# A change to a kernel

A Trainium2 kernel in Tile for eight cores. Each change is traced through the code before it is run; then its result is given, and at the end why.

## The inputs

From the reference program:

~~~python
D_MODEL = 2048
BATCH = 1
SEQ = 256
DEPTH = 2
N_A_LAYERS = DEPTH // 2
N_B_LAYERS = DEPTH - N_A_LAYERS
CONV_WIDTH = 31
CONV_DIM = D_MODEL
HEAD_DIM = 128
N_HEADS = D_MODEL // HEAD_DIM
ATTN_DIM = N_HEADS * HEAD_DIM
DILATED_GROUPS = ((128, 1), (512, 4), (2048, 16))
N_GROUPS = len(DILATED_GROUPS)
BLOCK = 128
N_BUCKETS = 32
MAX_EXACT = N_BUCKETS // 2
MAX_DISTANCE = 2048
EPS = 1e-6
kernel_name = "yoco_conformer_dilated_hybrid"
_drawn_inputs = setup_float32
def setup_float32(seed: int = 0) -> dict:
    key = jax.random.key(0)
    ks = jax.random.split(key, 16)
    f32 = jnp.float32
    D, E = D_MODEL, CONV_DIM
    nrm = lambda k, shape, scale: jax.random.normal(k, shape, f32) * scale
    return {
        "x": nrm(ks[0], (BATCH, SEQ, D), 1.0),
        "a_norm": 1.0 + nrm(ks[1], (N_A_LAYERS, D), 0.02),
        "a_w_in": nrm(ks[2], (N_A_LAYERS, D, 3 * E), D ** -0.5),
        "a_conv_w": nrm(ks[3], (N_A_LAYERS, CONV_WIDTH, E), CONV_WIDTH ** -0.5),
        "a_conv_b": nrm(ks[4], (N_A_LAYERS, E), 0.02),
        "a_ln_g": 1.0 + nrm(ks[5], (N_A_LAYERS, E), 0.02),
        "a_ln_b": nrm(ks[6], (N_A_LAYERS, E), 0.02),
        "a_w_out": nrm(ks[7], (N_A_LAYERS, E, D), E ** -0.5),
        "kv_norm": 1.0 + nrm(ks[8], (D,), 0.02),
        "w_kv": nrm(ks[9], (D, 2 * N_GROUPS * ATTN_DIM), D ** -0.5),
        "b_norm": 1.0 + nrm(ks[10], (N_B_LAYERS, D), 0.02),
        "b_w_in": nrm(ks[11], (N_B_LAYERS, D, (N_GROUPS + 1) * ATTN_DIM), D ** -0.5),
        "b_w_out": nrm(ks[12], (N_B_LAYERS, ATTN_DIM, D), ATTN_DIM ** -0.5),
        "rel_bias": nrm(ks[13], (N_BUCKETS, N_HEADS), 0.2),
        "final_norm": 1.0 + nrm(ks[14], (D,), 0.02),
    }
def setup_float32(seed=0):
    import zlib
    import numpy as np
    out = dict(_drawn_inputs(seed))
    spreads = {}
    factors = {'a_norm': 5.271,
     'a_conv_b': 3.67,
     'a_ln_g': 6.616,
     'a_ln_b': 7.917,
     'kv_norm': 8.0,
     'b_norm': 8.0,
     'rel_bias': 3.376,
     'final_norm': 2.785}
    for name, (base, spread) in spreads.items():
        noise = np.random.default_rng([zlib.crc32(name.encode()), seed]).standard_normal(out[name].shape)
        drawn = base * np.exp(spread * noise) if base else spread * noise
        out[name] = __import__('jax').numpy.asarray(drawn.astype(out[name].dtype))
    for name, factor in factors.items():
        out[name] = (out[name] * factor).astype(out[name].dtype)
    return out
def setup_inputs():
    return {k: jnp.asarray(v).astype(jnp.bfloat16) for k, v in setup_float32(0).items()}
~~~

## The kernel

This version passes the check below. Parts that the changes do not touch are left out, as marked.

~~~python
import math
import ml_dtypes
import numpy as np
from concourse import bass, mybir
BF = mybir.dt.bfloat16
HF = mybir.dt.float16
F32 = mybir.dt.float32
ACT = mybir.ActivationFunctionType
ALU = mybir.AluOpType
AX = mybir.AxisListType
ENG = mybir.EngineType
D = 2048
S = 256
KT = 16
TAPS = 31
PAD = TAPS - 1
EPS = 1e-6
HD = 128
NG = 3
NEG = -1.0e30
GROUP = [list(range(8))]
ALL = ("core_a", "core_b", "hbm")
# ... lines 23 to 35 left out
def _bucket(d):
    if d < 16:
        return d
    v = np.float32(math.log(d / 16.0) / math.log(2048 / 16) * 16)
    return min(16 + int(v), 31)
def _tables():
    onehot = np.zeros((32, 384), np.float32)
    mask = np.zeros((2, NG, 384), np.float32)
    for x in range(384):
        d = 255 - x
        if d >= 0:
            onehot[_bucket(d), x] = 1.0
        for g, (win, dil) in enumerate(((128, 1), (512, 4), (2048, 16))):
            ok = d >= 0 and d % dil == 0 and d // dil <= win // dil
            mask[:, g, x] = 0.0 if ok else NEG
    return onehot, mask
def kernel(tc, ins, outs):
# ... lines 53 to 57 left out
    with (
        tc.tile_pool(name="cst", bufs=1) as cst,
        tc.tile_pool(name="wts", bufs=8) as wts,
        tc.tile_pool(name="act", bufs=1) as sb,
        tc.tile_pool(name="tmp", bufs=2) as tmp,
        tc.tile_pool(name="drm", bufs=1, space=bass.MemoryType.DRAM) as drm,
        tc.tile_pool(name="ps", bufs=3, space=bass.MemoryType.PSUM) as ps,
        tc.tile_pool(name="psb", bufs=2, space=bass.MemoryType.PSUM) as psb,
        tc.tile_pool(name="pso", bufs=1, space=bass.MemoryType.PSUM) as pso,
    ):
        st_all = sb.tile([8, 2, 256], F32, name="st_all")
        y_all = sb.tile([128, 2, 8, 2, 128], HF, name="y_all")
        ss_all = sb.tile([8, 2, 128], F32, name="ss_all")
        xk_all = sb.tile([128, 2, 8, 2, 128], HF, name="xk_all")
        xb_all = sb.tile([128, 2, 8, 2, 128], HF, name="xb_all")
        o_all = y_all
        f_all = xk_all[:].rearrange("p h r c f -> p h r (c f)").bitcast(BF)
        fs_all = sb.tile([128, 2, 8, 1], F32, name="fs_all")
# ... lines 76 to 82 left out
        ):
            sems = list(cc.sems)
            def bcast(out_ap, in_ap, pattern):
                sem = sems.pop(0)
                inc = cc.remote_dma_broadcast_einops(out_ap, in_ap, remote_sem=sem, repeat=pattern)
                trig = cc.last_trigger
                cc.wait_inc(sem, inc, acquire=[out_ap])
                return trig
            def after(inst, dep):
                tc.add_manual_dep(
                    inst.ins,
                    dep.ins.name,
                    mybir.DependencyInfo(mybir.DependencyClass.Sync, mybir.DependencyReason.DATA),
                    reason="dma pacing",
                )
            nc.scalar.preload_act_table_set("natural_log_exp_and_others")
            x_d = ins["x"].rearrange("o (t p) d -> p (o t) d", p=128)
            xin = [tmp.tile([128, D], BF, tag="xs", bufs=3, name="xin%d" % h) for h in range(2)]
            for q in range(2):
                nc.sync.dma_start(out=xin[0][:, q * 1024:(q + 1) * 1024], in_=x_d[:, 0, q * 1024:(q + 1) * 1024])
            rows_p = cst.tile([16, 128], BF, name="rows_p")
            nc.vector.memset(rows_p[:], 0.0)
            rows = cst.tile([16, 128], BF, name="rows")
            rows_c = cst.tile([64, 128], BF, name="rows_c")
            nc.sync.dma_start(out=rows[0:16, :], in_=ins["a_norm"][0, :].rearrange("(k p) -> k p", p=128))
            nc.sync.dma_start(out=rows_c[0:31, :], in_=ins["a_conv_w"][0, :, 0:128])
            nc.sync.dma_start(out=rows_c[31:62, :], in_=ins["a_conv_w"][0, :, 128:256])
            pid = nc.sync.partition_id()
            def wload(name, view, parts=2, dep=None):
                t = wts.tile([128, KT, 256], BF, tag="w", name=name)
                v = view.rearrange("(k p) e -> p k e", p=128)
                n = KT // parts
                for i in range(parts):
                    di = nc.sync.dma_start(out=t[:, i * n:(i + 1) * n, :], in_=v[:, i * n:(i + 1) * n, :])
                    if dep is not None:
                        after(di, dep)
                return t
            def colsl(w, part):
                return w[:, bass.ds(pid * 256 + part * D, 256)]
            a_w = ins["a_w_in"][0]
            w_b = wload("w_b", colsl(a_w, 1))
            for q in range(2):
                nc.sync.dma_start(out=xin[1][:, q * 1024:(q + 1) * 1024], in_=x_d[:, 1, q * 1024:(q + 1) * 1024])
            w_a = wload("w_a", colsl(a_w, 0))
            for i, nm in enumerate(("a_conv_b", "a_ln_g", "a_ln_b", "kv_norm", "b_norm")):
                v = ins[nm][0, :] if nm != "kv_norm" else ins[nm][:]
                nc.sync.dma_start(out=rows_p[2 * i:2 + 2 * i, :], in_=v.rearrange("(k p) -> k p", p=128))
            w_z = wload("w_z", colsl(a_w, 2))
            g = nc.gpsimd
            idf = cst.tile([128, 128], F32, name="idf")
            g.memset(idf[:], 1.0)
            g.affine_select(
                out=idf[:], in_=idf[:], compare_op=ALU.is_equal, fill=0.0, base=0, pattern=[[-1, 128]], channel_multiplier=1
            )
            idb = cst.tile([128, 128], BF, name="idb")
            g.tensor_copy(idb[:], idf[:])
            xr = sb.tile([128, 2, 256], BF, name="xr")
            nc.sync.dma_start(out=xr[:], in_=ins["x"][:, :, bass.ds(pid * 256, 256)].rearrange("o (t p) d -> p (o t) d", p=128))
            oh = cst.tile([32, 384], BF, name="oh")
            nc.sync.dma_start(out=oh[:], in_=oh_d[:, :])
            rb = cst.tile([32, 2], BF, name="rb")
            nc.sync.dma_start(out=rb[:], in_=ins["rel_bias"][:, :])
            mk = cst.tile([2 * NG, 384], F32, name="mk")
            nc.sync.dma_start(out=mk[:], in_=mask_d.rearrange("a b f -> (a b) f"))
            gf = cst.tile([128, 256], BF, name="gf")
            nc.sync.dma_start(out=gf[:], in_=ins["final_norm"][:].partition_broadcast(128))
            jrev = cst.tile([128, 128], BF, name="jrev")
            nc.sync.dma_start(out=jrev[:], in_=jrev_d[:, :])
            w_oa = wload("w_oa", ins["a_w_out"][0])
            wz_t = cst.tile([128, 512], BF, name="wz_t")
            nc.vector.memset(wz_t[:], 0.0)
            epsb = cst.tile([128, 1], F32, name="epsb")
            nc.vector.memset(epsb[:], EPS)
            mean_c = cst.tile([128, 1], BF, name="mean_c")
            nc.vector.memset(mean_c[:], 1.0 / D)
            mean_h = cst.tile([128, 1], HF, name="mean_h")
            nc.vector.memset(mean_h[:], 1.0 / D)
            ones8 = cst.tile([8, 128], F32, name="ones8")
            nc.vector.memset(ones8[:], 1.0)
            onesf = cst.tile([128, 128], F32, name="onesf")
            nc.vector.memset(onesf[:], 1.0)
            sc_bc = sb.tile([128, 2, 256], F32, name="sc_bc")
            sci_tok = sb.tile([128, 2], F32, name="sci_tok")
            pw = pso.tile([128, 512], F32, tag="po", name="pw")
            for i in range(9):
                nc.tensor.matmul(pw[:], wz_t[:, 0:128], wz_t[:], start=True, stop=True)
            def rstd_from(out, ms, tmp_tile):
                nc.scalar.activation(tmp_tile, ms, ACT.Ln, bias=epsb[:], scale=1.0)
                nc.scalar.activation(out, tmp_tile, ACT.Exp, scale=-0.5)
            def sg1(e, in_, **kw):
                nc.scalar.activation(e, in_, ACT.Exp, scale=-1.0, **kw)
            def sg2(e):
                nc.vector.tensor_scalar(e, e, 1e18, 1.0, ALU.min, ALU.add)
            def sg3(e):
                nc.scalar.activation(e, e, ACT.Ln)
                nc.scalar.activation(e, e, ACT.Exp, scale=-1.0)
            def sigmoid(e, in_):
                sg1(e, in_)
                sg2(e)
                sg3(e)
            prm_a = cst.tile([128, 96], F32, name="prm_a")
            prm = cst.tile([128, 16], F32, name="prm")
            hT = sb.tile([128, 2, KT, 128], HF, tag="hT", name="hT")
            scs = []
            rss = []
            def x_norm(h):
                ssa = tmp.tile([128, 4], F32, tag="ssa", name="ssa")
                for q in range(4):
                    cs = slice(q * 512, (q + 1) * 512)
                    sq = tmp.tile([128, 512], BF, tag="sqj%d" % (q % 2), name="sq")
                    if q % 2 == 0:
                        nc.scalar.activation(
                            sq[:], xin[h][:, cs], ACT.Square, scale=D ** -0.5, accum_out=ssa[:, q:q + 1]
                        )
                    else:
                        nc.vector.scalar_tensor_tensor(
                            sq[:], xin[h][:, cs], 1.0 / D, xin[h][:, cs], ALU.mult, ALU.mult, accum_out=ssa[:, q:q + 1]
                        )
                ss = tmp.tile([128, 1], F32, tag="ss", name="ss")
                nc.vector.reduce_sum(ss[:], ssa[:], axis=AX.X)
                rs = tmp.tile([128, 1], F32, tag="rs", name="rs")
                rstd_from(rs[:], ss[:], ss[:])
                dd = tmp.tile([128, 2, 128], BF, tag="dd", name="dd")
                nc.vector.tensor_scalar(dd[:, 0, :], idf[:], rs[:], None, ALU.mult)
                nc.vector.scalar_tensor_tensor(dd[:, 1, :], idf[:], rs[:], dd[:, 0, :], ALU.mult, ALU.subtract)
                rss.append(rs)
                return dd
            def x_scale(h):
                rs = rss[h]
                sc = tmp.tile([128, 2], F32, tag="sc", name="sc")
                nc.vector.tensor_scalar(sc[:, 0:1], rs[:], 1.0, None, ALU.min)
                nc.vector.reciprocal(sc[:, 1:2], sc[:, 0:1])
                nc.vector.tensor_copy(sci_tok[:, h:h + 1], sc[:, 1:2])
                scs.append(sc)
            def x_tr(h, dd):
                for q in range(4):
                    pt = ps.tile([128, 4, 128], F32, tag="pj", name="pt")
                    for j in range(4):
                        k = q * 4 + j
                        for i in range(2):
                            nc.tensor.matmul(
                                pt[:, j, :], xin[h][:, k * 128:(k + 1) * 128], dd[:, i, :], start=(i == 0), stop=(i == 1)
                            )
                    if q == 1:
                        for j in range(4):
                            k = q * 4 + j
                            nc.scalar.mul(hT[:, h, k, :], pt[:, j, :], prm_a[:, k:k + 1])
                    else:
                        nc.vector.tensor_tensor(
                            hT[:, h, q * 4:q * 4 + 4, :],
                            pt[:],
                            prm_a[:, q * 4:q * 4 + 4].unsqueeze(2).to_broadcast([128, 4, 128]),
                            ALU.mult,
                        )
            dg = cst.tile([128, 2, TAPS, 128], BF, name="dg")
            pa = ps.tile([128, 512], BF, tag="pj", name="pa")
            nc.tensor.transpose(pa[:, 0:16], rows[0:16, :], idb[0:16, 0:16])
            nc.tensor.transpose(pa[:, 32:94], rows_c[0:62, :], idb[0:62, 0:62])
            dd0 = x_norm(0)
            nc.scalar.copy(prm_a[:, 32:94], pa[:, 32:94])
            nc.scalar.copy(prm_a[:, 0:16], pa[:, 0:16])
            for ct in range(2):
                g.affine_select(
                    out=dg[:, ct],
                    in_=prm_a[:, 32 + 31 * ct:63 + 31 * ct].unsqueeze(2).to_broadcast([128, TAPS, 128]),
                    compare_op=ALU.is_equal,
                    fill=0.0,
                    base=0,
                    pattern=[[0, TAPS], [-1, 128]],
                    channel_multiplier=1,
                )
            x_tr(0, dd0)
            x_scale(0)
            u = sb.tile([128, 2, PAD + S], HF, name="u")
            nc.vector.memset(u[:, :, 0:PAD], 0.0)
            szA = sb.tile([128, 2, S], F32, name="szA")
            def newA():
                return ps.tile([128, 2, 128], F32, tag="pj", name="pA")
            def projA(p, w, h, cts=(0, 1)):
                for ct in cts:
                    for k in range(KT):
                        nc.tensor.matmul(
                            p[:, ct, :], w[:, k, ct * 128:(ct + 1) * 128], hT[:, h, k, :], start=(k == 0), stop=(k == KT - 1)
                        )
            def newE():
                return tmp.tile([128, 2, 128], F32, tag="eb", bufs=3, name="e")
            def u_mul(h, p, sg):
                nc.vector.tensor_tensor(u[:, :, PAD + h * 128:PAD + (h + 1) * 128], p[:], sg[:], ALU.mult)
            def z_mul(h, p, sg):
                nc.vector.tensor_tensor(szA[:, :, h * 128:(h + 1) * 128], p[:], sg[:], ALU.mult)
            c_sb = sb.tile([128, 2, 2, 128], HF, name="c_sb")
            csq = sb.tile([128, 2, 2, 128], BF, name="csq")
# ... lines 275 to 281 left out
            def params():
                pr = ps.tile([128, 512], BF, tag="pj", name="pr")
                nc.tensor.transpose(pr[:, 0:16], rows_p[:], idb[0:16, 0:16])
                nc.vector.tensor_copy(prm[:], pr[:, 0:16])
                nc.vector.tensor_scalar(prm[:, 10:12], prm[:, 4:6], -1.0, None, ALU.mult)
            def conv(h, cts=(0, 1)):
                for ct in cts:
                    p = ps.tile([128, 512], F32, tag="pj", name="pc")
                    for i in range(TAPS):
                        nc.tensor.matmul(
                            p[:, 0:128],
                            dg[:, ct, i, :],
                            u[:, ct, h * 128 + i:h * 128 + i + 128],
                            start=(i == 0),
                            stop=(i == TAPS - 1),
                        )
                    nc.vector.tensor_scalar(c_sb[:, h, ct, :], p[:, 0:128], cb(ct), None, ALU.add)
                    nc.scalar.activation(csq[:, h, ct, :], p[:, 0:128], ACT.Square, bias=cb(ct))
            def stats(h):
                p = pso.tile([128, 512], F32, tag="po", name="pst")
                for ct in range(2):
                    nc.tensor.matmul(p[0:1, 0:128], mean_h[:], c_sb[:, h, ct, :], start=(ct == 0), stop=(ct == 1))
                for ct in range(2):
                    nc.tensor.matmul(p[0:1, 128:256], mean_c[:], csq[:, h, ct, :], start=(ct == 0), stop=(ct == 1))
                st = tmp.tile([1, 256], F32, tag="st", name="st")
                nc.scalar.copy(st[:], p[0:1, 0:256])
                trig["e1%d" % h] = bcast(st_all[:, h, :], st[:], "R p f -> S (R p) f")
            def ln_mm(h):
                p = pso.tile([128, 2, 128], F32, tag="po", name="pl")
                nc.tensor.matmul(p[:].rearrange("p a b -> p (a b)"), ones8[:], st_all[:, h, :], start=True, stop=True)
                return p
            def ln_rs(h, p):
                d = tmp.tile([128, 2, 128], F32, tag="d", name="d")
                va = tmp.tile([128, 128], F32, tag="va", name="va")
                mu = tmp.tile([128, 128], F32, tag="m2", name="mu")
                nc.vector.tensor_copy(mu[:], p[:, 0, :])
                nc.vector.tensor_tensor(va[:], mu[:], p[:, 0, :], ALU.mult)
                nc.vector.tensor_tensor(va[:], p[:, 1, :], va[:], ALU.subtract)
                nc.vector.tensor_scalar(va[:], va[:], 0.0, None, ALU.max)
                rstd_from(va[:], va[:], va[:])
                nc.vector.tensor_tensor(
                    d[:], c_sb[:, h, :, :], mu[:].unsqueeze(1).to_broadcast([128, 2, 128]), ALU.subtract
                )
                return d, va
            def ln_x(h, d, va, e):
                for ct in range(2):
                    nc.vector.scalar_tensor_tensor(d[:, ct, :], d[:, ct, :], lg(ct), va[:], ALU.mult, ALU.mult)
                    sg1(e[:, ct, :], d[:, ct, :], bias=nlb(ct))
            def ln_q(h, d, q):
                for ct in range(2):
                    nc.vector.scalar_tensor_tensor(
                        q[:, ct, :], d[:, ct, :], lb(ct), szA[:, ct, h * 128:(h + 1) * 128], ALU.add, ALU.mult
                    )
            def ln_y(h, q, e):
                y = tmp.tile([128, 2, 128], HF, tag="y", name="y")
                for ct in range(2):
                    nc.vector.tensor_tensor(y[:, ct, :], q[:, ct, :], e[:, ct, :], ALU.mult)
                    trig["e2%d" % h] = bcast(y_all[:, h, :, ct, :], y[:, ct, :], "R p f -> S p R f")
            x1T = sb.tile([128, 2, S], F32, name="x1T")
            xres = sb.tile([128, 2, S], F32, name="xres")
            bsrc = sb.tile([128, 2, 2, 128], HF, name="bsrc")
            def prep_s(h):
                dsc = tmp.tile([128, 2, 128], F32, tag="d", name="dsc")
                for i in range(2):
                    nc.vector.tensor_scalar(dsc[:, i, :], idf[:], scs[h][:, i:i + 1], None, ALU.mult)
                p = ps.tile([128, 512], F32, tag="pj", name="psc")
                nc.tensor.matmul(p[:, 0:256], onesf[:], dsc[:].rearrange("p a b -> p (a b)"), start=True, stop=True)
                nc.scalar.copy(sc_bc[:, h, :], p[:, 0:256])
            def prep_x(h):
                pt = ps.tile([128, 4, 128], BF, tag="pj", name="pt")
                for ct in range(2):
                    nc.tensor.transpose(pt[:, ct, :], xr[:, h, ct * 128:(ct + 1) * 128], idb[:])
                nc.vector.tensor_copy(xres[:, :, h * 128:(h + 1) * 128], pt[:, 0:2, :])
            KORD = list(range(0, KT, 2)) + list(range(1, KT, 2))
            def outA(h, ct, sq):
                hs = slice(h * 128, (h + 1) * 128)
                p = ps.tile([128, 512], F32, tag="pj", name="pO")
                for k in KORD:
                    nc.tensor.matmul(
                        p[:, 0:128],
                        w_oa[:, k, ct * 128:(ct + 1) * 128],
                        y_all[:, h, k // 2, k % 2, :],
                        start=(k == KORD[0]),
                        stop=(k == KORD[-1]),
                    )
                ksrc = tmp.tile([128, 128], HF, tag="ksrc", name="ksrc")
                nc.vector.tensor_tensor(x1T[:, ct, hs], p[:, 0:128], xres[:, ct, hs], ALU.add)
                nc.vector.scalar_tensor_tensor(
                    ksrc[:], x1T[:, ct, hs], gk(ct), sc_bc[:, h, 0:128], ALU.mult, ALU.mult
                )
                trig["e3%d" % h] = bcast(xk_all[:, h, :, ct, :], ksrc[:], "R p f -> S p R f")
                nc.scalar.activation(sq[:, ct, :], x1T[:, ct, hs], ACT.Square)
            def bsrc_e3b(h):
                hs = slice(h * 128, (h + 1) * 128)
                for ct in range(2):
                    nc.vector.scalar_tensor_tensor(
                        bsrc[:, h, ct, :], x1T[:, ct, hs], gb(ct), sc_bc[:, h, 0:128], ALU.mult, ALU.mult
                    )
                trig["e3b%d" % h] = bcast(xb_all[:, h], bsrc[:, h], "R p c f -> S p R c f")
            def ssx(h, sq):
                p = pso.tile([128, 512], F32, tag="po", name="pss")
                for ct in range(2):
                    nc.tensor.matmul(p[0:1, 0:128], mean_c[:], sq[:, ct, :], start=(ct == 0), stop=(ct == 1))
                st = tmp.tile([1, 128], F32, tag="st3", name="st3")
                nc.scalar.copy(st[:], p[0:1, 0:128])
                trig["e3s%d" % h] = bcast(ss_all[:, h, :], st[:], "R p f -> S (R p) f")
            rbc = sb.tile([128, S], F32, name="rbc")
            rtok = sb.tile([128, 2], F32, name="rtok")
            def rstdB(h):
                p = pso.tile([128, 512], F32, tag="po", name="pr")
                nc.tensor.matmul(p[:, 0:128], ones8[:], ss_all[:, h, :], start=True, stop=True)
                nc.tensor.matmul(p[:, 128:129], ss_all[:, h, :], ones8[:, 0:1], start=True, stop=True)
                l1 = tmp.tile([128, 129], F32, tag="l1", name="l1")
                rstd_from(l1[:], p[:, 0:129], l1[:])
                nc.vector.tensor_tensor(rtok[:, h:h + 1], l1[:, 128:129], sci_tok[:, h:h + 1], ALU.mult)
                nc.vector.tensor_tensor(rbc[:, h * 128:(h + 1) * 128], l1[:, 0:128], sc_bc[:, h, 128:256], ALU.mult)
            v_sb = sb.tile([128, 2, NG, 256], BF, name="v_sb")
            def mmV(gi, h):
                p = ps.tile([128, 512], F32, tag="pj", name="pV")
                for k in KORD:
                    nc.tensor.matmul(
                        p[:, 0:256], xk_all[:, h, k // 2, k % 2, :], w_v[gi][:, k, :], start=(k == KORD[0]), stop=(k == KORD[-1])
                    )
                return p
            def evV(gi, h, p):
                nc.scalar.mul(v_sb[:, h, gi, :], p[:, 0:256], rtok[:, h:h + 1])
            def projT(w, src, hd):
                p = ps.tile([128, 512], F32, tag="pj", name="pT")
                for k in KORD:
                    nc.tensor.matmul(
                        p[:, 0:256],
                        w[:, k, hd * 128:(hd + 1) * 128],
                        src[:, :, k // 2, k % 2, :],
                        start=(k == KORD[0]),
                        stop=(k == KORD[-1]),
                    )
                return p
            brev = []
            def bias_tiles():
                rb3 = cst.tile([32, 2, NG], BF, name="rb3")
                nc.vector.tensor_copy(rb3[:], rb[:].unsqueeze(2).to_broadcast([32, 2, NG]))
                pb = pso.tile([128, 512], F32, tag="po", name="pb")
                nc.tensor.matmul(pb[0:2 * NG, 0:384], rb3[:].rearrange("p a b -> p (a b)"), oh[:], start=True, stop=True)
                brow = cst.tile([2 * NG, 384], BF, name="brow")
                nc.vector.tensor_tensor(brow[:], mk[:], pb[0:2 * NG, 0:384], ALU.add)
                bd = drm.tile([2 * NG, 384], BF, name="bd")
                g.dma_start(out=bd[:], in_=brow[:])
                return bd
            def bias_load(bd, dep):
                for t in range(2):
                    n = 128 * (t + 1)
                    bt = cst.tile([128, 2, NG, n], BF, name="brev%d" % t)
                    src = bass.AP(bd[:].tensor, bd[:].offset + 128 * (1 - t), [[1, 128], [384, 6], [1, n]])
                    bi = g.dma_start(out=bt[:].rearrange("p a b f -> p (a b) f"), in_=src)
                    after(bi, dep)
                    brev.append(bt)
            def mmK(hd, h):
                p = ps.tile([128, 512], F32, tag="pj", name="pK")
                for k in KORD:
                    nc.tensor.matmul(
                        p[:, 0:128],
                        w_k[0][:, k, hd * 128:(hd + 1) * 128],
                        xk_all[:, h, k // 2, k % 2, :],
                        start=(k == KORD[0]),
                        stop=(k == KORD[-1]),
                    )
                return p
            def evK(hd, h, p):
                hs = slice(h * 128, (h + 1) * 128)
                nc.vector.tensor_tensor(kT[:, hd, 0, hs], p[:, 0:128], rbc[:, hs], ALU.mult)
            w_kv = ins["w_kv"]
            b_w = ins["b_w_in"][0]
            w_v = [None] * NG
            w_k = [None] * NG
            w_v[0] = wload("w_v0", colsl(w_kv, 1))
            p_b0 = newA()
            projA(p_b0, w_b, 0)
            dd1 = x_norm(1)
            e_b0 = newE()
            sigmoid(e_b0[:], p_b0[:])
            p_a0 = newA()
            projA(p_a0, w_a, 0)
            x_scale(1)
            u_mul(0, p_a0, e_b0)
            x_tr(1, dd1)
            params()
            prep_s(0)
            conv(0, (0,))
            prep_s(1)
            conv(0, (1,))
            p_z0 = newA()
            projA(p_z0, w_z, 0, (0,))
            stats(0)
            w_v[1] = wload("w_v1", colsl(w_kv, 3), dep=trig["e10"])
            projA(p_z0, w_z, 0, (1,))
            e_z0 = newE()
            sigmoid(e_z0[:], p_z0[:])
            p_b1 = newA()
            projA(p_b1, w_b, 1, (0,))
            z_mul(0, p_z0, e_z0)
            pl = ln_mm(0)
            d, va = ln_rs(0, pl)
            projA(p_b1, w_b, 1, (1,))
            e_b1 = newE()
            sg1(e_b1[:], p_b1[:])
            e_y = newE()
            ln_x(0, d, va, e_y)
            sg2(e_b1[:])
            sg3(e_b1[:])
            q = tmp.tile([128, 2, 128], F32, tag="q", name="q")
            for ct in range(2):
                sg2(e_y[:, ct, :])
                sg3(e_y[:, ct, :])
            ln_q(0, d, q)
            ln_y(0, q, e_y)
            w_v[2] = wload("w_v2", colsl(w_kv, 5), dep=trig["e20"])
            p_a1 = newA()
            projA(p_a1, w_a, 1)
            u_mul(1, p_a1, e_b1)
            prep_x(0)
            prep_x(1)
            bd = bias_tiles()
            conv(1)
            sq0 = tmp.tile([128, 2, 128], BF, tag="sqx", name="sqx")
            outA(0, 0, sq0)
            stats(1)
            outA(0, 1, sq0)
            bsrc_e3b(0)
            w_k[0] = wload("w_k0", colsl(w_kv, 0), dep=trig["e30"])
            p_z1 = newA()
            projA(p_z1, w_z, 1, (0,))
            pl = ln_mm(1)
            d, va = ln_rs(1, pl)
            projA(p_z1, w_z, 1, (1,))
            e_z1 = newE()
            sg1(e_z1[:], p_z1[:])
            e_y = newE()
            ln_x(1, d, va, e_y)
            sg2(e_z1[:])
            sg3(e_z1[:])
            q = tmp.tile([128, 2, 128], F32, tag="q", name="q")
            for ct in range(2):
                sg2(e_y[:, ct, :])
                sg3(e_y[:, ct, :])
            z_mul(1, p_z1, e_z1)
            ln_q(1, d, q)
            ln_y(1, q, e_y)
            w_k[1] = wload("w_k1", colsl(w_kv, 2), dep=trig["e21"])
            kqT = sb.tile([128, 2, 2, NG, S], HF, tag="hT", name="kqT")
            kT = kqT[:, 0]
            qT = kqT[:, 1]
            ssx(0, sq0)
            p = mmV(0, 0)
            rstdB(0)
            evV(0, 0, p)
            evV(1, 0, mmV(1, 0))
            p = mmV(2, 0)
            evV(2, 0, p)
            sq1 = tmp.tile([128, 2, 128], BF, tag="sqx", name="sqx")
            outA(1, 0, sq1)
            outA(1, 1, sq1)
            w_k[2] = wload("w_k2", colsl(w_kv, 4), dep=trig["e31"])
            p0 = mmK(0, 0)
            ssx(1, sq1)
            evK(0, 0, p0)
            p1 = mmK(1, 0)
            bsrc_e3b(1)
            evK(1, 0, p1)
            dep = trig["e3b1"]
            w_q = [wload("w_q%d" % gi, colsl(b_w, gi), dep=dep) for gi in range(NG)]
# ... lines 552 to 554 left out
            szB = sb.tile([128, 2, S], F32, name="szB")
            y2 = sb.tile([128, 2, 2, 128], HF, name="y2")
            def projK(gi, hd):
                p = projT(w_k[gi], xk_all, hd)
                nc.vector.tensor_tensor(kT[:, hd, gi, :], p[:, 0:256], rbc[:], ALU.mult)
            def projQ(gi, hd):
                p = projT(w_q[gi], xb_all, hd)
                nc.vector.scalar_tensor_tensor(qT[:, hd, gi, :], p[:, 0:256], HD ** -0.5, rbc[:], ALU.mult, ALU.mult)
            def projZ(hd):
                p = projT(w_zb, xb_all, hd)
                zz = tmp.tile([128, S], F32, tag="zz", name="zz")
                nc.vector.tensor_tensor(zz[:], p[:, 0:256], rbc[:], ALU.mult)
                e = tmp.tile([128, S], F32, tag="ez", name="ez")
                sigmoid(e[:], zz[:])
                nc.vector.tensor_tensor(szB[:, hd, :], zz[:], e[:], ALU.mult)
            def att_s(hd, t):
                n = 128 * (t + 1)
                s = psb.tile([128, 1024], F32, tag="big", name="s")
# ... lines 573 to 582 left out
                nm = tmp.tile([128, 1], F32, tag="nm", name="nm")
                nc.vector.reduce_max(nm[:], sv, axis=AX.X, negate=True)
                pe = tmp.tile([128, 768], BF, tag="pe", name="pe")
                den = tmp.tile([128, 1], F32, tag="den", name="den")
                nc.scalar.activation(pe[:, 0:NG * n], sv, ACT.Exp, bias=nm[:], accum_out=den[:])
                return pe, den
            def att_d(pe, den):
                rd = tmp.tile([128, 1], F32, tag="rd", name="rd")
                nc.vector.reciprocal(rd[:], den[:])
                dr = tmp.tile([128, 128], BF, tag="dr", name="dr")
                nc.vector.tensor_scalar(dr[:], idb[:], rd[:], None, ALU.mult)
                return pe, dr
            def att_t(t, pe, dr):
                nblk = NG * (t + 1)
                ptp = psb.tile([128, 2, 512], F32, tag="big", name="ptp")
                hb = (nblk + 1) // 2
                pts = tmp.tile([128, 2, 384], BF, tag="pts", name="pts")
# ... lines 600 to 609 left out
                return pts
            def att_o(hd, t, pts, po):
                nb = t + 1
                hb = (NG * nb + 1) // 2
                for b in range(NG * nb):
                    gi, kb = b // nb, b % nb
                    nc.tensor.matmul(
                        po[:, t * 128:(t + 1) * 128],
                        v_sb[:, kb, gi, hd * 128:(hd + 1) * 128],
                        pts[:, b // hb, (b % hb) * 128:(b % hb + 1) * 128],
                        start=(b == 0),
                        stop=(b == NG * nb - 1),
                    )
            def att_y(hd, t, po):
                ts = slice(t * 128, (t + 1) * 128)
                nc.vector.tensor_tensor(y2[:, t, hd, :], po[:, ts], szB[:, hd, ts], ALU.mult)
            def send_y(hd, t):
                bcast(o_all[:, t, :, hd, :], y2[:, t, hd, :], "R p f -> S p R f")
            x1r = sb.tile([128, 2, 256], F32, name="x1r")
            def x1tok(h):
                p = ps.tile([128, 512], F32, tag="pj", name="px")
                for ct in range(2):
                    nc.tensor.transpose(p[:, ct * 128:(ct + 1) * 128], x1T[:, ct, h * 128:(h + 1) * 128], idf[:])
                nc.scalar.copy(x1r[:, h, :], p[:, 0:256])
# ... lines 634 to 652 left out
            po = pso.tile([128, 512], F32, tag="po", name="po0")
# ... lines 654 to 669 left out
            zz = tmp.tile([128, S], F32, tag="zz", name="zz")
            nc.vector.tensor_tensor(zz[:], p[:, 0:256], rbc[:], ALU.mult)
            e = tmp.tile([128, S], F32, tag="ez", name="ez")
            sg1(e[:], zz[:])
            a11 = att_d(*a11)
            x2 = sb.tile([128, 2, 256], F32, name="x2")
            x2g = sb.tile([128, 2, 256], BF, name="x2g")
            fs = sb.tile([128, 2, 1], F32, name="fs")
            pf = [ps.tile([128, 512], F32, tag="pj", name="pF%d" % h) for h in range(2)]
            def outB(h, hd):
                for r in range(8):
                    nc.tensor.matmul(
                        pf[h][:, 0:256],
                        o_all[:, h, r, hd, :],
                        w_ob[:, 2 * r + hd, :],
                        start=(hd == 0 and r == 0),
                        stop=(hd == 1 and r == 7),
                    )
# ... lines 688 to 692 left out
            po = pso.tile([128, 512], F32, tag="po", name="po1")
# ... lines 694 to 702 left out
            for h in range(2):
                nc.vector.tensor_tensor(x2[:, h, :], pf[h][:, 0:256], x1r[:, h, :], ALU.add)
                jk = tmp.tile([128, 256], BF, tag="jk", name="jk")
# ... lines 706 to 710 left out
            for h in range(2):
                sf = tmp.tile([128, 1], F32, tag="sf", name="sf")
                nc.vector.reduce_sum(sf[:], fs_all[:, h, :, 0], axis=AX.X)
                rstd_from(sf[:], sf[:], sf[:])
                ot = tmp.tile([128, 8, 256], BF, tag="xs", bufs=3, name="ot")
# ... lines 716 to 718 left out
~~~

## The check

Each version is built for the chip and then run in the instruction-level simulator with its race detector on. The run must end, and the outputs must be finite and agree with the reference within bounds. A version can fail by a data race, a semaphore race, a deadlock, NaN or inf, wrong values, a read of memory that it has not written, or a refusal by the build. The simulator fills memory that was never written with NaN and refuses most reads of bytes that still belong to an earlier tile. Tile gives a tile its slot at its first write; tiles of one tag take their slots in the order in which the code first writes them, while other ready work may be reordered; a deadlock over slots is found when the kernel is built.

## Change 1, to the kernel above

~~~diff
--- before.py
+++ after.py
@@ -107,6 +107,8 @@
             nc.sync.dma_start(out=rows[0:16, :], in_=ins["a_norm"][0, :].rearrange("(k p) -> k p", p=128))
             nc.sync.dma_start(out=rows_c[0:31, :], in_=ins["a_conv_w"][0, :, 0:128])
             nc.sync.dma_start(out=rows_c[31:62, :], in_=ins["a_conv_w"][0, :, 128:256])
+            for q in range(2):
+                nc.sync.dma_start(out=xin[1][:, q * 1024:(q + 1) * 1024], in_=x_d[:, 1, q * 1024:(q + 1) * 1024])
             pid = nc.sync.partition_id()
             def wload(name, view, parts=2, dep=None):
                 t = wts.tile([128, KT, 256], BF, tag="w", name=name)
@@ -121,8 +123,6 @@
                 return w[:, bass.ds(pid * 256 + part * D, 256)]
             a_w = ins["a_w_in"][0]
             w_b = wload("w_b", colsl(a_w, 1))
-            for q in range(2):
-                nc.sync.dma_start(out=xin[1][:, q * 1024:(q + 1) * 1024], in_=x_d[:, 1, q * 1024:(q + 1) * 1024])
             w_a = wload("w_a", colsl(a_w, 0))
             for i, nm in enumerate(("a_conv_b", "a_ln_g", "a_ln_b", "kv_norm", "b_norm")):
                 v = ins[nm][0, :] if nm != "kv_norm" else ins[nm][:]
@@ -149,6 +149,8 @@
             jrev = cst.tile([128, 128], BF, name="jrev")
             nc.sync.dma_start(out=jrev[:], in_=jrev_d[:, :])
             w_oa = wload("w_oa", ins["a_w_out"][0])
+            idh = cst.tile([128, 128], HF, name="idh")
+            g.tensor_copy(idh[:], idf[:])
             wz_t = cst.tile([128, 512], BF, name="wz_t")
             nc.vector.memset(wz_t[:], 0.0)
             epsb = cst.tile([128, 1], F32, name="epsb")
@@ -185,27 +187,26 @@
             hT = sb.tile([128, 2, KT, 128], HF, tag="hT", name="hT")
             scs = []
             rss = []
-            def x_norm(h):
-                ssa = tmp.tile([128, 4], F32, tag="ssa", name="ssa")
-                for q in range(4):
-                    cs = slice(q * 512, (q + 1) * 512)
-                    sq = tmp.tile([128, 512], BF, tag="sqj%d" % (q % 2), name="sq")
-                    if q % 2 == 0:
-                        nc.scalar.activation(
-                            sq[:], xin[h][:, cs], ACT.Square, scale=D ** -0.5, accum_out=ssa[:, q:q + 1]
-                        )
-                    else:
-                        nc.vector.scalar_tensor_tensor(
-                            sq[:], xin[h][:, cs], 1.0 / D, xin[h][:, cs], ALU.mult, ALU.mult, accum_out=ssa[:, q:q + 1]
-                        )
+            def x_sq(h, ssa, q, on_act):
+                cs = slice(q * 512, (q + 1) * 512)
+                sq = tmp.tile([128, 512], BF, tag="sqj%d" % on_act, name="sq")
+                if on_act:
+                    nc.scalar.activation(sq[:], xin[h][:, cs], ACT.Square, scale=D ** -0.5, accum_out=ssa[:, q:q + 1])
+                else:
+                    nc.vector.scalar_tensor_tensor(
+                        sq[:], xin[h][:, cs], 1.0 / D, xin[h][:, cs], ALU.mult, ALU.mult, accum_out=ssa[:, q:q + 1]
+                    )
+            def x_rs(h, ssa):
                 ss = tmp.tile([128, 1], F32, tag="ss", name="ss")
                 nc.vector.reduce_sum(ss[:], ssa[:], axis=AX.X)
                 rs = tmp.tile([128, 1], F32, tag="rs", name="rs")
                 rstd_from(rs[:], ss[:], ss[:])
+                rss.append(rs)
+                return rs
+            def x_diag(rs):
                 dd = tmp.tile([128, 2, 128], BF, tag="dd", name="dd")
                 nc.vector.tensor_scalar(dd[:, 0, :], idf[:], rs[:], None, ALU.mult)
                 nc.vector.scalar_tensor_tensor(dd[:, 1, :], idf[:], rs[:], dd[:, 0, :], ALU.mult, ALU.subtract)
-                rss.append(rs)
                 return dd
             def x_scale(h):
                 rs = rss[h]
@@ -214,7 +215,19 @@
                 nc.vector.reciprocal(sc[:, 1:2], sc[:, 0:1])
                 nc.vector.tensor_copy(sci_tok[:, h:h + 1], sc[:, 1:2])
                 scs.append(sc)
-            def x_tr(h, dd):
+            def tr_evac(h, q, pt):
+                if q == 1:
+                    for j in range(4):
+                        k = q * 4 + j
+                        nc.scalar.mul(hT[:, h, k, :], pt[:, j, :], prm_a[:, k:k + 1])
+                else:
+                    nc.vector.tensor_tensor(
+                        hT[:, h, q * 4:q * 4 + 4, :],
+                        pt[:],
+                        prm_a[:, q * 4:q * 4 + 4].unsqueeze(2).to_broadcast([128, 4, 128]),
+                        ALU.mult,
+                    )
+            def x_tr_diag(h, dd):
                 for q in range(4):
                     pt = ps.tile([128, 4, 128], F32, tag="pj", name="pt")
                     for j in range(4):
@@ -223,24 +236,28 @@
                             nc.tensor.matmul(
                                 pt[:, j, :], xin[h][:, k * 128:(k + 1) * 128], dd[:, i, :], start=(i == 0), stop=(i == 1)
                             )
-                    if q == 1:
-                        for j in range(4):
-                            k = q * 4 + j
-                            nc.scalar.mul(hT[:, h, k, :], pt[:, j, :], prm_a[:, k:k + 1])
-                    else:
-                        nc.vector.tensor_tensor(
-                            hT[:, h, q * 4:q * 4 + 4, :],
-                            pt[:],
-                            prm_a[:, q * 4:q * 4 + 4].unsqueeze(2).to_broadcast([128, 4, 128]),
-                            ALU.mult,
-                        )
+                    tr_evac(h, q, pt)
+            def x_tr(h, xs):
+                for q in range(4):
+                    pt = ps.tile([128, 4, 128], HF, tag="pj", name="pt")
+                    for j in range(4):
+                        k = q * 4 + j
+                        nc.tensor.transpose(pt[:, j, :], xs[:, k * 128:(k + 1) * 128], idh[:])
+                    tr_evac(h, q, pt)
             dg = cst.tile([128, 2, TAPS, 128], BF, name="dg")
             pa = ps.tile([128, 512], BF, tag="pj", name="pa")
             nc.tensor.transpose(pa[:, 0:16], rows[0:16, :], idb[0:16, 0:16])
             nc.tensor.transpose(pa[:, 32:94], rows_c[0:62, :], idb[0:62, 0:62])
-            dd0 = x_norm(0)
+            ssa0 = tmp.tile([128, 4], F32, tag="ssa", name="ssa")
+            for q in range(4):
+                x_sq(0, ssa0, q, 1 - q % 2)
+            rs0 = x_rs(0, ssa0)
+            dd0 = x_diag(rs0)
             nc.scalar.copy(prm_a[:, 32:94], pa[:, 32:94])
             nc.scalar.copy(prm_a[:, 0:16], pa[:, 0:16])
+            ssa1 = tmp.tile([128, 4], F32, tag="ssa", name="ssa")
+            x_sq(1, ssa1, 0, 1)
+            x_sq(1, ssa1, 1, 1)
             for ct in range(2):
                 g.affine_select(
                     out=dg[:, ct],
@@ -251,8 +268,9 @@
                     pattern=[[0, TAPS], [-1, 128]],
                     channel_multiplier=1,
                 )
-            x_tr(0, dd0)
-            x_scale(0)
+            x_tr_diag(0, dd0)
+            x_sq(1, ssa1, 2, 1)
+            x_sq(1, ssa1, 3, 0)
             u = sb.tile([128, 2, PAD + S], HF, name="u")
             nc.vector.memset(u[:, :, 0:PAD], 0.0)
             szA = sb.tile([128, 2, S], F32, name="szA")
@@ -298,11 +316,13 @@
                     nc.vector.tensor_scalar(c_sb[:, h, ct, :], p[:, 0:128], cb(ct), None, ALU.add)
                     nc.scalar.activation(csq[:, h, ct, :], p[:, 0:128], ACT.Square, bias=cb(ct))
             def stats(h):
-                p = pso.tile([128, 512], F32, tag="po", name="pst")
+                p = psb.tile([128, 1024], F32, tag="big", name="pst")
                 for ct in range(2):
                     nc.tensor.matmul(p[0:1, 0:128], mean_h[:], c_sb[:, h, ct, :], start=(ct == 0), stop=(ct == 1))
                 for ct in range(2):
                     nc.tensor.matmul(p[0:1, 128:256], mean_c[:], csq[:, h, ct, :], start=(ct == 0), stop=(ct == 1))
+                return p
+            def stats_send(h, p):
                 st = tmp.tile([1, 256], F32, tag="st", name="st")
                 nc.scalar.copy(st[:], p[0:1, 0:256])
                 trig["e1%d" % h] = bcast(st_all[:, h, :], st[:], "R p f -> S (R p) f")
@@ -313,14 +333,12 @@
             def ln_rs(h, p):
                 d = tmp.tile([128, 2, 128], F32, tag="d", name="d")
                 va = tmp.tile([128, 128], F32, tag="va", name="va")
-                mu = tmp.tile([128, 128], F32, tag="m2", name="mu")
-                nc.vector.tensor_copy(mu[:], p[:, 0, :])
-                nc.vector.tensor_tensor(va[:], mu[:], p[:, 0, :], ALU.mult)
+                nc.scalar.activation(va[:], p[:, 0, :], ACT.Square)
                 nc.vector.tensor_tensor(va[:], p[:, 1, :], va[:], ALU.subtract)
                 nc.vector.tensor_scalar(va[:], va[:], 0.0, None, ALU.max)
                 rstd_from(va[:], va[:], va[:])
                 nc.vector.tensor_tensor(
-                    d[:], c_sb[:, h, :, :], mu[:].unsqueeze(1).to_broadcast([128, 2, 128]), ALU.subtract
+                    d[:], c_sb[:, h, :, :], p[:, 0:1, :].to_broadcast([128, 2, 128]), ALU.subtract
                 )
                 return d, va
             def ln_x(h, d, va, e):
@@ -340,10 +358,12 @@
             x1T = sb.tile([128, 2, S], F32, name="x1T")
             xres = sb.tile([128, 2, S], F32, name="xres")
             bsrc = sb.tile([128, 2, 2, 128], HF, name="bsrc")
-            def prep_s(h):
-                dsc = tmp.tile([128, 2, 128], F32, tag="d", name="dsc")
+            def prep_d(h):
+                dsc = tmp.tile([128, 2, 128], F32, tag="dsc", name="dsc")
                 for i in range(2):
                     nc.vector.tensor_scalar(dsc[:, i, :], idf[:], scs[h][:, i:i + 1], None, ALU.mult)
+                return dsc
+            def prep_s(h, dsc):
                 p = ps.tile([128, 512], F32, tag="pj", name="psc")
                 nc.tensor.matmul(p[:, 0:256], onesf[:], dsc[:].rearrange("p a b -> p (a b)"), start=True, stop=True)
                 nc.scalar.copy(sc_bc[:, h, :], p[:, 0:256])
@@ -353,8 +373,7 @@
                     nc.tensor.transpose(pt[:, ct, :], xr[:, h, ct * 128:(ct + 1) * 128], idb[:])
                 nc.vector.tensor_copy(xres[:, :, h * 128:(h + 1) * 128], pt[:, 0:2, :])
             KORD = list(range(0, KT, 2)) + list(range(1, KT, 2))
-            def outA(h, ct, sq):
-                hs = slice(h * 128, (h + 1) * 128)
+            def outA(h, ct):
                 p = ps.tile([128, 512], F32, tag="pj", name="pO")
                 for k in KORD:
                     nc.tensor.matmul(
@@ -364,6 +383,9 @@
                         start=(k == KORD[0]),
                         stop=(k == KORD[-1]),
                     )
+                return p
+            def outA_ev(h, ct, p, sq):
+                hs = slice(h * 128, (h + 1) * 128)
                 ksrc = tmp.tile([128, 128], HF, tag="ksrc", name="ksrc")
                 nc.vector.tensor_tensor(x1T[:, ct, hs], p[:, 0:128], xres[:, ct, hs], ALU.add)
                 nc.vector.scalar_tensor_tensor(
@@ -379,7 +401,7 @@
                     )
                 trig["e3b%d" % h] = bcast(xb_all[:, h], bsrc[:, h], "R p c f -> S p R c f")
             def ssx(h, sq):
-                p = pso.tile([128, 512], F32, tag="po", name="pss")
+                p = psb.tile([128, 1024], F32, tag="big", name="pss")
                 for ct in range(2):
                     nc.tensor.matmul(p[0:1, 0:128], mean_c[:], sq[:, ct, :], start=(ct == 0), stop=(ct == 1))
                 st = tmp.tile([1, 128], F32, tag="st3", name="st3")
@@ -417,15 +439,17 @@
                     )
                 return p
             brev = []
-            def bias_tiles():
+            def bias_rb():
                 rb3 = cst.tile([32, 2, NG], BF, name="rb3")
                 nc.vector.tensor_copy(rb3[:], rb[:].unsqueeze(2).to_broadcast([32, 2, NG]))
-                pb = pso.tile([128, 512], F32, tag="po", name="pb")
+                return rb3
+            def bias_tiles(rb3):
+                pb = psb.tile([128, 1024], F32, tag="big", name="pb")
                 nc.tensor.matmul(pb[0:2 * NG, 0:384], rb3[:].rearrange("p a b -> p (a b)"), oh[:], start=True, stop=True)
                 brow = cst.tile([2 * NG, 384], BF, name="brow")
                 nc.vector.tensor_tensor(brow[:], mk[:], pb[0:2 * NG, 0:384], ALU.add)
                 bd = drm.tile([2 * NG, 384], BF, name="bd")
-                g.dma_start(out=bd[:], in_=brow[:])
+                nc.sync.dma_start(out=bd[:], in_=brow[:])
                 return bd
             def bias_load(bd, dep):
                 for t in range(2):
@@ -456,43 +480,52 @@
             w_v[0] = wload("w_v0", colsl(w_kv, 1))
             p_b0 = newA()
             projA(p_b0, w_b, 0)
-            dd1 = x_norm(1)
+            rs1 = x_rs(1, ssa1)
+            xs1 = tmp.tile([128, D], HF, tag="xs", bufs=3, name="xs")
             e_b0 = newE()
-            sigmoid(e_b0[:], p_b0[:])
+            sg1(e_b0[:], p_b0[:])
+            for q in range(4):
+                nc.vector.tensor_scalar(
+                    xs1[:, q * 512:(q + 1) * 512], xin[1][:, q * 512:(q + 1) * 512], rs1[:], None, ALU.mult
+                )
+            sg2(e_b0[:])
+            sg3(e_b0[:])
             p_a0 = newA()
             projA(p_a0, w_a, 0)
+            x_scale(0)
+            u_mul(0, p_a0, e_b0)
+            x_tr(1, xs1)
+            params()
             x_scale(1)
-            u_mul(0, p_a0, e_b0)
-            x_tr(1, dd1)
-            params()
-            prep_s(0)
-            conv(0, (0,))
-            prep_s(1)
-            conv(0, (1,))
+            dsc = [prep_d(0), prep_d(1)]
+            rb3 = bias_rb()
+            conv(0)
             p_z0 = newA()
             projA(p_z0, w_z, 0, (0,))
-            stats(0)
+            stats_send(0, stats(0))
             w_v[1] = wload("w_v1", colsl(w_kv, 3), dep=trig["e10"])
             projA(p_z0, w_z, 0, (1,))
             e_z0 = newE()
-            sigmoid(e_z0[:], p_z0[:])
+            sg1(e_z0[:], p_z0[:])
+            bd = bias_tiles(rb3)
+            pl = ln_mm(0)
             p_b1 = newA()
-            projA(p_b1, w_b, 1, (0,))
+            projA(p_b1, w_b, 1)
+            d, va = ln_rs(0, pl)
+            sg2(e_z0[:])
+            sg3(e_z0[:])
+            e_y = newE()
+            ln_x(0, d, va, e_y)
             z_mul(0, p_z0, e_z0)
-            pl = ln_mm(0)
-            d, va = ln_rs(0, pl)
-            projA(p_b1, w_b, 1, (1,))
+            q = tmp.tile([128, 2, 128], F32, tag="q", name="q")
             e_b1 = newE()
             sg1(e_b1[:], p_b1[:])
-            e_y = newE()
-            ln_x(0, d, va, e_y)
-            sg2(e_b1[:])
-            sg3(e_b1[:])
-            q = tmp.tile([128, 2, 128], F32, tag="q", name="q")
             for ct in range(2):
                 sg2(e_y[:, ct, :])
                 sg3(e_y[:, ct, :])
             ln_q(0, d, q)
+            sg2(e_b1[:])
+            sg3(e_b1[:])
             ln_y(0, q, e_y)
             w_v[2] = wload("w_v2", colsl(w_kv, 5), dep=trig["e20"])
             p_a1 = newA()
@@ -500,24 +533,29 @@
             u_mul(1, p_a1, e_b1)
             prep_x(0)
             prep_x(1)
-            bd = bias_tiles()
+            prep_s(0, dsc[0])
+            prep_s(1, dsc[1])
             conv(1)
             sq0 = tmp.tile([128, 2, 128], BF, tag="sqx", name="sqx")
-            outA(0, 0, sq0)
-            stats(1)
-            outA(0, 1, sq0)
+            p0 = outA(0, 0)
+            ps1 = stats(1)
+            p1 = outA(0, 1)
+            stats_send(1, ps1)
+            outA_ev(0, 0, p0, sq0)
+            p_z1 = newA()
+            projA(p_z1, w_z, 1, (0,))
+            outA_ev(0, 1, p1, sq0)
+            pl = ln_mm(1)
+            projA(p_z1, w_z, 1, (1,))
+            ssx(0, sq0)
+            d, va = ln_rs(1, pl)
             bsrc_e3b(0)
             w_k[0] = wload("w_k0", colsl(w_kv, 0), dep=trig["e30"])
-            p_z1 = newA()
-            projA(p_z1, w_z, 1, (0,))
-            pl = ln_mm(1)
-            d, va = ln_rs(1, pl)
-            projA(p_z1, w_z, 1, (1,))
             e_z1 = newE()
             sg1(e_z1[:], p_z1[:])
             e_y = newE()
+            sg2(e_z1[:])
             ln_x(1, d, va, e_y)
-            sg2(e_z1[:])
             sg3(e_z1[:])
             q = tmp.tile([128, 2, 128], F32, tag="q", name="q")
             for ct in range(2):
@@ -530,7 +568,6 @@
             kqT = sb.tile([128, 2, 2, NG, S], HF, tag="hT", name="kqT")
             kT = kqT[:, 0]
             qT = kqT[:, 1]
-            ssx(0, sq0)
             p = mmV(0, 0)
             rstdB(0)
             evV(0, 0, p)
@@ -538,8 +575,8 @@
             p = mmV(2, 0)
             evV(2, 0, p)
             sq1 = tmp.tile([128, 2, 128], BF, tag="sqx", name="sqx")
-            outA(1, 0, sq1)
-            outA(1, 1, sq1)
+            outA_ev(1, 0, outA(1, 0), sq1)
+            outA_ev(1, 1, outA(1, 1), sq1)
             w_k[2] = wload("w_k2", colsl(w_kv, 4), dep=trig["e31"])
             p0 = mmK(0, 0)
             ssx(1, sq1)
~~~

### Trace

1. Hunks in order.
 - The `xin[1]` loads move ahead of `w_b` (tag `xs`).
 - `idh` [128,128] HF is added on gpsimd.
 - `x_norm` becomes `x_sq`/`x_rs`/`x_diag` (tags `ssa`, `sqj0/1`, `ss`, `rs`, `dd`).
 - `x_tr` becomes `x_tr_diag` plus a transpose form through an HF PSUM tile in `pj`, both evacuated by `tr_evac`.
 - `stats`, `ssx` and `pb` move from `po` to `big`; `stats_send` is split off.
 - `ln_rs` drops `mu` and reads PSUM directly.
 - `prep_s` splits, with `dsc` under its own tag; `outA` splits into `outA`/`outA_ev`.
 - `bias_tiles` splits, and its store goes from gpsimd to sync.
 - The main sequence is reordered.

2. Square sums. For h=0 the calls pass `1 - q % 2` = 1,0,1,0, which is the old engine choice. For h=1, q=0,1,2 go to ACT and q=3 to DVE. Does `reduce_sum(ss[:], ssa[:])` read an unwritten column? Columns 0 to 3 of `ssa1` are all written before `x_rs(1, ssa1)`. Both forms give x²/D: the ACT one by `scale=D ** -0.5` before the square, the DVE one by `1.0 / D`. Tag `ssa` has two slots for two tiles.

3. `rss`. `x_scale(0)` now runs after `x_rs(1, ...)`. Could rs1 take rs0's slot? Tag `rs` has bufs=2 and only rs0 and rs1 exist, so rs0 survives. Appends are in order 0, 1. `scs` is filled by `x_scale(0)` and `x_scale(1)` before `prep_d(0)` and `prep_d(1)` index it. The two `dsc` tiles have two slots under `tag="dsc"` and are consumed by `prep_s(0, dsc[0])` and `prep_s(1, dsc[1])`.

4. `xs` slots: xin0, xin1, xs1 fill the three. xs1 is 2048 × 2 = 4096 bytes, as are xin and `ot` (8·256·2). The two `ot` tiles come at the end and take slots whose readers (`x_tr_diag`, the `xs1` scaling) finished long before. There is no cycle.

5. The fp16 transpose. `xs1` is written in quarters 0–511, 512–1023, 1024–1535 and 1536–2047, which covers every k slice (k=0: 0–127, k=7: 896–1023, k=15: 1920–2047). `idh` is written by `g.tensor_copy(idh[:], idf[:])`, after the `affine_select` that makes `idf`. Input, identity and output are all HF. The Trainium skill's PSUM page says a transpose writes the input dtype and pairs 2-byte elements into words. Does the pairing misplace anything? Each output is a unit-step run of 128 starting at byte 0, 256, 512 or 768: even length and aligned, so each element lands at its own address. The transposes clear the bank's bits each time, but nothing accumulates in `pt`. Narrow reads from PSUM are legal for both evacuating engines. `tr_evac` has one PSUM input, with `prm_a` in SBUF.

6. Values: normalized x has unit scale, so fp16 keeps 11 significant bits, the precision `hT` already has. `xin * rs` then times `a_norm` equals the old diagonal product. The extra rounding is about 2^-11 relative.

7. `ln_rs`. `Square` of `p[:, 0, :]` gives mean² in `va`; `p[:, 1, :] - va` is the variance, clamped at 0. The subtraction uses `p[:, 0:1, :].to_broadcast([128, 2, 128])`: the size-1 middle dimension becomes a repeat, the same values as `mu` broadcast. Are two PSUM inputs taken anywhere? In the first subtract `va` is in SBUF; in the last `c_sb` is. Is there a bank conflict, since ACT and DVE both read `pl`? The DVE variance subtract needs ACT's `va`, and Tile orders any two engines on one bank of one tile. The later `rstd_from` on ACT touches only `va`, `epsb` in SBUF. This closes.

8. PSUM space: `ps` 3 banks, `psb` 2×2 banks, `pso` 1, total 8, unchanged. In `big`, `pst` uses row 0 columns 0–255 (1024 B) and `pb` columns 0–383 (1536 B), each inside the first bank. In `stats` the second group's start clears bits after the first group has closed, and the data stay. First writes in `big` go pst0, pb, pst1, pss0, pss1, then attention. pst1 waits for the `st` copy of pst0; pss0 waits for the `brow` add; pss1 waits for `stats_send(1, ps1)`. None of those releases needs a later `big` tile.

9. `po`: pw, pl0, pl1, pr0, pr1, po0, po1. pl1 waits for the last subtract of `ln_rs(0, ...)`; `pr` in `rstdB(0)` waits for `ln_rs(1, pl)`, which precedes it in the code.

10. `pj` has three slots. In the middle, p_z0, p_b1 and p_a1 are live together. The first `prep_x` tile needs p_z0 or p_b1 back: `z_mul(0, ...)` frees one and `sg1(e_b1[:], p_b1[:])` the other, both needing only earlier work. Later p0, p1 and p_z1 are held. Is a fourth requested before a release? `outA_ev(0, 0, p0, sq0)` precedes p_z1, `outA_ev(0, 1, ...)` follows it, and the next new `pj` tile is `mmV(0, 0)`, after both. At most three are live. In the h=1 tail each `outA` is evacuated at once. `ps1` does not shadow `ps`.

11. `eb` has three slots: e_b0, e_z0, e_y, e_b1, e_z1, e_y. e_b1 reuses e_b0's slot, freed by `u_mul(0, ...)`; e_z1 reuses e_z0's, freed by `z_mul(0, ...)`; the last e_y needs the first `e_y`, freed by `ln_y(0, q, e_y)`. All releases stand earlier in the code. `d` and `va` have two tiles each.

12. Broadcasts. New order: e10, e20 twice, e11, e30 twice, e3s0, e3b0, e21 twice, then h=1 ones. `sems.pop(0)` runs as often as before, and every core builds the same list, so a semaphore still belongs to one exchange. Does PE block on `ln_mm(0)` before its own send? The `st` copy precedes it, depends only on `stats(0)`, and on ACT it stands before `sg1(e_z0[:])`. `ln_mm(1)` follows `stats_send(1, ps1)`. Each core sends before it consumes. The `trig` keys are set before use: e10, e20, e30, e21, e31, e3b1.

13. Remote overwrite of `y_all` as `o_all`: a sender's attention needs K and V from `xk_all` h=1 of all peers, and a peer sends `ksrc` only from its `outA(1, ct)` result. The send for ct=1 follows the last reads of `y_all`; that dependence survives the split.

14. Reads moved against their writers. `sc_bc` is written by both `prep_s` calls before `outA_ev(0, ...)`. `xres` comes from `prep_x` before that. `sq0` has both halves before `ssx(0, sq0)`. `prm` is written by `params()` before `conv(0)`. `rb3` is written before `bias_tiles(rb3)`.

15. The `bd` store now sits on sync and the `brev` loads on gpsimd. The DMA page says queue placement orders no read after write; only the completion semaphore does. Which line closes it? `src = bass.AP(bd[:].tensor, ...)` names the same tile tensor, so Tile records the read after the write, with its semaphore. Its last element is 127+1920+255 = 2302 < 2304. On sync the store waits for `brow`, which needs mk, rb and oh, loaded earlier. `w_v1` ahead of it waits only for e10's trigger, so there is no cycle. The dtypes match, so the hardware path may carry it. The call to `bias_load` is left out.

16. Space: `dsc` adds 2048 B, `idh` 256 B, `m2` removes 1024 B, a net +1280 B per partition. The growth is small.

17. No fault found. The riskiest new access is the `bd` read across queues, closed by the shared `bd[:].tensor` in `src`; after it comes the fp16 PSUM transpose, closed by aligned, even runs. The forecast is a pass.

Verdict before the run: it passes the check (chance of passing: 87 in 100).

### Result

The version passed the check.

## Why change 1 passed

A near version deadlocked:

~~~text
concourse.bass_interp.DeadlockException: Deadlock detected!
Tile pss_831 (needed by I-832, InstMatmult from kernel.py::406) is waiting for a slot of tag 'po' of pool 'pso' (bufs=1); all of that tag's slots are held by pl_813.
If the tiles on a line above must be live at the same time, raise bufs= for their tag or give some of them another tag.
Core 0, ins I-833, InstMatmult from kernel.py::406 deadlocked waiting for instruction I-832, InstMatmult from kernel.py::406 to start in instruction I-833
Core 0, ins I-835, InstTensorCopy from kernel.py::408 deadlocked waiting for instruction I-833, InstMatmult from kernel.py::406 to complete in instruction I-835
[cut]
~~~

From that version to this one:

~~~diff
--- before.py
+++ after.py
@@ -317,5 +317,5 @@
                     nc.scalar.activation(csq[:, h, ct, :], p[:, 0:128], ACT.Square, bias=cb(ct))
             def stats(h):
-                p = pso.tile([128, 512], F32, tag="po", name="pst")
+                p = psb.tile([128, 1024], F32, tag="big", name="pst")
                 for ct in range(2):
                     nc.tensor.matmul(p[0:1, 0:128], mean_h[:], c_sb[:, h, ct, :], start=(ct == 0), stop=(ct == 1))
@@ -402,5 +402,5 @@
                 trig["e3b%d" % h] = bcast(xb_all[:, h], bsrc[:, h], "R p c f -> S p R c f")
             def ssx(h, sq):
-                p = pso.tile([128, 512], F32, tag="po", name="pss")
+                p = psb.tile([128, 1024], F32, tag="big", name="pss")
                 for ct in range(2):
                     nc.tensor.matmul(p[0:1, 0:128], mean_c[:], sq[:, ct, :], start=(ct == 0), stop=(ct == 1))
@@ -445,5 +445,5 @@
                 return rb3
             def bias_tiles(rb3):
-                pb = pso.tile([128, 512], F32, tag="po", name="pb")
+                pb = psb.tile([128, 1024], F32, tag="big", name="pb")
                 nc.tensor.matmul(pb[0:2 * NG, 0:384], rb3[:].rearrange("p a b -> p (a b)"), oh[:], start=True, stop=True)
                 brow = cst.tile([2 * NG, 384], BF, name="brow")
~~~

The place that could most easily break is the second layer-norm exchange. In the code `pl = ln_mm(1)` takes the only slot of tag `po`. `ssx(0, sq0)` is called after one `projA` call, and only after it comes `d, va = ln_rs(1, pl)`, whose last instruction still reads `p[:, 0:1, :]`. So `pl` is live while `pss` is first written.

What keeps this right is `p = psb.tile([128, 1024], F32, tag="big", name="pss")`: `pss` draws from a two-slot tag and does not need `pl` back.

The near version had `pso.tile([128, 512], F32, tag="po", name="pss")` there. Its message says that `pss_831` waits for a slot of `po` (bufs=1), held by `pl_813`. The reads that would free `pl` are written after `pss`; that they are what waits is likely, since the printed part of the message stops before them.

The kernel before the change kept `pss` in `po` safely, because `ssx(0, sq0)` stood after both `ln_rs(1, pl)` and `ln_y(1, q, e_y)`.

The moves of `pst` and `pb` were not run separately.

On a chip. No chip run of this version is shown, and a pass in the simulator leaves that open.

The trace in hindsight. Steps 8 and 9 decide it: `pss` is counted in `big`, and `pl1` is freed by `ln_rs(1, pl)` before `pr` in `rstdB(0)`. Neither says that `pl` is live across `ssx(0, sq0)`, the overlap that made the change of tag necessary.

Step 12's list, "e11, e30 twice, e3s0, e3b0", is right: in the code `outA_ev(0, 1, p1, sq0)` sends the second e30 before `ssx(0, sq0)`.

Step 10's "p_z0, p_b1 and p_a1 are live together" is only a worst case. `z_mul(0, p_z0, e_z0)` stands before `p_a1 = newA()`, so code order does not require it; but the third slot lets TensorE write `p_a1` before VectorE has run that read.

Step 15 leans on the left-out call of `bias_load`; the pass settles its doubt in the simulator.

To carry over. When a call that first writes a PSUM tile is moved between another tile's first write and its last read, check that the two do not share a tag with bufs=1.
